# FFN input sums for the first half moved from GpSimd to the Vector engine, with the Vector order reworked around the mix-to-FFN seam

A Trainium2 kernel in raw Bass, reviewed for correctness before it was run.

## The reference

~~~python
import jax, jax.numpy as jnp
from jax import lax
import numpy as np
D_MODEL = 1024
BATCH = 1
SEQ = 2048
DEPTH = 1
MIX_WIDTH = D_MODEL
RET_HEADS = 8
RET_WIDTH = MIX_WIDTH // 2
RET_V_DIM = RET_WIDTH // RET_HEADS
RET_QK_DIM = RET_V_DIM // 2
RET_CHUNK = 128
RET_ROT_BASE = 10000.0
ATT_HEADS = 8
ATT_WIDTH = MIX_WIDTH - RET_WIDTH
ATT_HEAD_DIM = ATT_WIDTH // ATT_HEADS
DILATED_PATTERNS = ((128, 1), (512, 4), (2048, 16))
ATT_BLOCK = 128
ROPE_THETA = 500000.0
ROPE_DIM = ATT_HEAD_DIM // 4
D_FF = -(-8 * D_MODEL // (3 * 256)) * 256
RMS_EPS = 1e-6
GN_EPS = 1e-5
PROJ_SPLITS = (RET_HEADS * RET_QK_DIM, RET_HEADS * RET_QK_DIM, RET_WIDTH, RET_WIDTH,
               ATT_WIDTH, ATT_WIDTH, ATT_WIDTH)
PROJ_WIDTH = sum(PROJ_SPLITS)
kernel_name = 'hybrid_retention_dilated_attn_block'
def rms_norm(x, g):
    xf = x.astype(jnp.float32)
    y = xf * lax.rsqrt(jnp.mean(xf * xf, axis=-1, keepdims=True) + RMS_EPS)
    return (y * g.astype(jnp.float32)).astype(x.dtype)
def apply_rotary(x, pos, inv_freq):
    rot = 2 * inv_freq.shape[0]
    ang = pos.astype(jnp.float32)[:, :, None] * inv_freq[None, None, :]
    cos = jnp.cos(ang)[:, :, None, :]
    sin = jnp.sin(ang)[:, :, None, :]
    xr = x[..., :rot].astype(jnp.float32)
    x1, x2 = xr[..., :rot // 2], xr[..., rot // 2:]
    out = jnp.concatenate([x1 * cos - x2 * sin, x1 * sin + x2 * cos], axis=-1).astype(x.dtype)
    return jnp.concatenate([out, x[..., rot:]], axis=-1)
def retention_branch(q, k, v, g, pos):
    B, S, H, dk = q.shape
    dv = v.shape[-1]
    inv_freq = 1.0 / (RET_ROT_BASE ** jnp.linspace(0.0, 1.0, dk // 2, dtype=jnp.float32))
    q = apply_rotary(q, pos, inv_freq)
    k = apply_rotary(k, pos, inv_freq) * (dk ** -0.5)
    C = RET_CHUNK
    N = S // C
    log_g = jnp.log1p(-jnp.exp2(-5.0 - jnp.arange(H, dtype=jnp.float32)))
    idx = jnp.arange(C, dtype=jnp.float32)
    diff = idx[:, None] - idx[None, :]
    inner_decay = jnp.where(diff >= 0, jnp.exp(log_g[:, None, None] * jnp.maximum(diff, 0.0)), 0.0)
    q_decay = jnp.exp(log_g[:, None] * (idx + 1.0)[None, :])
    k_decay = jnp.exp(log_g[:, None] * (C - 1.0 - idx)[None, :])
    chunk_decay = jnp.exp(log_g * C)
    qc = q.reshape(B, N, C, H, dk)
    kc = k.reshape(B, N, C, H, dk)
    vc = v.reshape(B, N, C, H, dv)
    scores = jnp.einsum('bnchd,bnmhd->bnhcm', qc, kc) * inner_decay
    inner = jnp.einsum('bnhcm,bnmhe->bnche', scores, vc)
    kv = jnp.einsum('bnchd,hc,bnche->nbhde', kc, k_decay, vc)
    def step(state, kv_i):
        return chunk_decay[None, :, None, None] * state + kv_i, state
    _, prev_states = lax.scan(step, jnp.zeros((B, H, dk, dv), dtype=kv.dtype), kv)
    cross = jnp.einsum('bnchd,nbhde,hc->bnche', qc, prev_states, q_decay)
    out = (inner + cross).reshape(B, S, H, dv).astype(jnp.float32)
    mu = jnp.mean(out, axis=-1, keepdims=True)
    var = jnp.mean(jnp.square(out - mu), axis=-1, keepdims=True)
    out = ((out - mu) * lax.rsqrt(var + GN_EPS)).astype(v.dtype)
    return (out * jax.nn.silu(g)).reshape(B, S, H * dv)
def dilated_pattern(q, k, v, window, dilation):
    B, S, H, D = q.shape
    Lc = S // dilation
    wc = window // dilation
    nb = -(-Lc // ATT_BLOCK)
    Lp = nb * ATT_BLOCK
    def to_classes(t):
        return t.reshape(B, Lc, dilation, H, D).transpose(0, 2, 3, 1, 4)
    qc = jnp.pad(to_classes(q), ((0, 0), (0, 0), (0, 0), (0, Lp - Lc), (0, 0)))
    qb = qc.reshape(B, dilation, H, nb, ATT_BLOCK, D)
    kv_pad = ((0, 0), (0, 0), (0, 0), (ATT_BLOCK, Lp - Lc), (0, 0))
    kb = jnp.pad(to_classes(k), kv_pad).reshape(B, dilation, H, nb + 1, ATT_BLOCK, D)
    vb = jnp.pad(to_classes(v), kv_pad).reshape(B, dilation, H, nb + 1, ATT_BLOCK, D)
    kcat = jnp.concatenate([kb[:, :, :, :-1], kb[:, :, :, 1:]], axis=-2)
    vcat = jnp.concatenate([vb[:, :, :, :-1], vb[:, :, :, 1:]], axis=-2)
    s = jnp.einsum('brhnqd,brhnkd->brhnqk', qb, kcat).astype(jnp.float32) * (D ** -0.5)
    a = jnp.arange(ATT_BLOCK)
    kk = jnp.arange(2 * ATT_BLOCK)
    blk = jnp.arange(nb)
    dist = ATT_BLOCK + a[:, None] - kk[None, :]
    key_idx = blk[:, None] * ATT_BLOCK - ATT_BLOCK + kk[None, :]
    mask = ((dist >= 0) & (dist <= wc))[None, :, :] & (key_idx >= 0)[:, None, :]
    s = jnp.where(mask, s, -jnp.inf)
    m = jnp.max(s, axis=-1, keepdims=True)
    p = jnp.exp(s - m)
    den = jnp.sum(p, axis=-1)
    o = jnp.einsum('brhnqk,brhnkd->brhnqd', p.astype(v.dtype), vcat).astype(jnp.float32) / den[..., None]
    lse = m[..., 0] + jnp.log(den)
    o = o.reshape(B, dilation, H, Lp, D)[:, :, :, :Lc].transpose(0, 3, 1, 2, 4).reshape(B, S, H, D)
    lse = lse.reshape(B, dilation, H, Lp)[:, :, :, :Lc].transpose(0, 3, 1, 2).reshape(B, S, H)
    return o, lse
def dilated_attention_branch(q, k, v, pos):
    B, S, H, D = q.shape
    inv_freq = ROPE_THETA ** (-jnp.arange(0, ROPE_DIM, 2, dtype=jnp.float32) / ROPE_DIM)
    q = apply_rotary(q, pos, inv_freq)
    k = apply_rotary(k, pos, inv_freq)
    outs, lses = [], []
    for window, dilation in DILATED_PATTERNS:
        o, lse = dilated_pattern(q, k, v, window, dilation)
        outs.append(o)
        lses.append(lse)
    w = jax.nn.softmax(jnp.stack(lses, axis=0), axis=0)
    out = jnp.sum(w[..., None] * jnp.stack(outs, axis=0), axis=0)
    return out.astype(v.dtype).reshape(B, S, H * D)
def setup_inputs(seed: int = 0) -> dict:
    key = jax.random.key(seed)
    ks = jax.random.split(key, 12)
    def gain(k):
        return 1.0 + 0.05 * jax.random.normal(k, (DEPTH, D_MODEL), jnp.float32)
    x = jax.random.normal(ks[0], (BATCH, SEQ, D_MODEL), jnp.float32)
    offsets = jax.random.randint(ks[1], (BATCH, 1), 0, 4096, dtype=jnp.int32)
    positions = (jnp.arange(SEQ, dtype=jnp.int32)[None, :] + offsets).astype(jnp.int32)
    w_in = jax.random.normal(ks[2], (DEPTH, D_MODEL, PROJ_WIDTH), jnp.float32) * D_MODEL ** -0.5
    w_out = jax.random.normal(ks[3], (DEPTH, MIX_WIDTH, D_MODEL), jnp.float32) * MIX_WIDTH ** -0.5
    w_gate = jax.random.normal(ks[4], (DEPTH, D_MODEL, D_FF), jnp.float32) * D_MODEL ** -0.5
    w_up = jax.random.normal(ks[5], (DEPTH, D_MODEL, D_FF), jnp.float32) * D_MODEL ** -0.5
    w_down = jax.random.normal(ks[6], (DEPTH, D_FF, D_MODEL), jnp.float32) * D_FF ** -0.5
    return {'x': x, 'positions': positions, 'w_in': w_in, 'w_out': w_out,
            'g_pre_mix': gain(ks[7]), 'g_post_mix': gain(ks[8]),
            'g_pre_ffn': gain(ks[9]), 'g_post_ffn': gain(ks[10]),
            'w_gate': w_gate, 'w_up': w_up, 'w_down': w_down}
def reference(x, positions, w_in, w_out, g_pre_mix, g_post_mix, g_pre_ffn, g_post_ffn, w_gate, w_up, w_down):
    B, S, _ = x.shape
    split_idx = list(np.cumsum(PROJ_SPLITS)[:-1])
    for l in range(DEPTH):
        h = rms_norm(x, g_pre_mix[l])
        proj = h @ w_in[l]
        rq, rk, rv, rg, aq, ak, av = jnp.split(proj, split_idx, axis=-1)
        ret = retention_branch(rq.reshape(B, S, RET_HEADS, RET_QK_DIM),
                               rk.reshape(B, S, RET_HEADS, RET_QK_DIM),
                               rv.reshape(B, S, RET_HEADS, RET_V_DIM),
                               rg.reshape(B, S, RET_HEADS, RET_V_DIM), positions)
        att = dilated_attention_branch(aq.reshape(B, S, ATT_HEADS, ATT_HEAD_DIM),
                                       ak.reshape(B, S, ATT_HEADS, ATT_HEAD_DIM),
                                       av.reshape(B, S, ATT_HEADS, ATT_HEAD_DIM), positions)
        mix = jnp.concatenate([ret, att], axis=-1) @ w_out[l]
        x = x + rms_norm(mix, g_post_mix[l])
        h = rms_norm(x, g_pre_ffn[l])
        f = (jax.nn.silu(h @ w_gate[l]) * (h @ w_up[l])) @ w_down[l]
        x = x + rms_norm(f, g_post_ffn[l])
    return x
_drawn_inputs = setup_inputs
def setup_inputs(seed=0):
    import zlib
    import numpy as np
    out = dict(_drawn_inputs(seed))
    spreads = {}
    factors = {}
    for name, (base, spread) in spreads.items():
        noise = np.random.default_rng([zlib.crc32(name.encode()), seed]).standard_normal(out[name].shape)
        drawn = base * np.exp(spread * noise) if base else spread * noise
        out[name] = __import__('jax').numpy.asarray(drawn.astype(out[name].dtype))
    for name, factor in factors.items():
        out[name] = (out[name] * factor).astype(out[name].dtype)
    return out
~~~

## The kernel before

This version passed the check below.

Parts that the change does not touch are left out, as marked.

~~~python
import math
from contextlib import ExitStack
import concourse.bass as bass
from concourse import mybir
F32 = mybir.dt.float32
F32R = mybir.dt.float32r
I32 = mybir.dt.int32
ACT = mybir.ActivationFunctionType
ALU = mybir.AluOpType
AX = mybir.AxisListType
P = 128
SEQ = 2048
DM = 1024
KT = DM // P
CHUNKS = SEQ // P
GROUP = 512
GROUPS = SEQ // GROUP
RET_HEADS, RET_DK, RET_DV = 8, 32, 64
ATT_HEADS, ATT_D = 8, 64
RET_QK = RET_HEADS * RET_DK
WIDTH = RET_HEADS * RET_DV
PROJ = 2 * RET_QK + 5 * WIDTH
RQ, RK, RV, RG = 0, RET_QK, 2 * RET_QK, 2 * RET_QK + WIDTH
AQ = RG + WIDTH
AK, AV = AQ + WIDTH, AQ + 2 * WIDTH
ROPE = ATT_D // 4
D_FF = 2816
PATTERNS = (1, 4, 16)
RMS_EPS, GN_EPS = 1e-6, 1e-5
NEG = -1e30
AO_W = 2 * ATT_D + 4
class Mem:
# ... lines 33 to 35 left out
    def sb(self, name, shape, dt=F32, side="left"):
        return self.ctx.enter_context(self.nc.sbuf_tensor(f"{self.phase}_{name}", shape, dt, side=side))
    def ps(self, name, shape, dt=F32):
        return self.ctx.enter_context(self.nc.psum_tensor(f"{self.phase}_psum_{name}", shape, dt))
    def sem(self, name):
        self.given.append(self.nc.alloc_semaphore(f"{self.phase}_{name}"))
# ... lines 42 to 51 left out
SECTIONS = ((RG // 256, 1, "silu"), (RQ // 256, 2, "ret"), (AQ // 256, 4, "att"), (RG // 256 + 1, 1, "silu"))
QK_DMAS = 12
HALVES = (slice(0, GROUP), slice(GROUP, SEQ))
VALUE_LOADS = 3 * CHUNKS // 4
FRAME = 8192
FRAMES = 1664
AREA = FRAMES + 17 * FRAME
# ... lines 59 to 81 left out
def project(nc, D, first):
    pairs = sum(n for _, n, _ in SECTIONS)
    NR, NX, NS = 4, 2, 4
    C_ADDED = 2
    SWAP = {"ret": [(i + RET_DK // 2) % RET_DK for i in range(RET_DK)],
            "att": [(i + ROPE // 2) % ROPE if i < ROPE else i for i in range(32)]}
    with ExitStack() as ctx:
# ... lines 89 to 112 left out
        LATE = (QK_DMAS - 2, QK_DMAS - 1, 2 * QK_DMAS - 2, 2 * QK_DMAS - 1)
# ... lines 114 to 136 left out
        VALUES = 2 * CHUNKS
# ... lines 138 to 144 left out
        with nc.Block() as block:
# ... lines 146 to 249 left out
            def _(dve):
                def split_tile(pos, s):
# ... lines 252 to 254 left out
                    dve.wait_ge(hi_split, t + 1)
                    nc.vector.tensor_tensor(w_lo[s][:], w_raw[s][:], w_hi[s][:].bitcast(F32), ALU.subtract).then_inc(split, 1)
                def split_v_w(i, ks):
                    for k in ks:
                        dve.wait_ge(v_hi_split, KT * i + k + 1)
                        nc.vector.tensor_tensor(v_lo[i][:, k], v_raw[i][:, k], v_hi[i][:, k].bitcast(F32),
                                                ALU.subtract).then_inc(v_split, 1)
                def mean(c):
                    x = c % NS
                    dve.wait_ge(summed, c + 1)
                    nc.vector.tensor_scalar(meansq[:, x:x + 1], sumsq[:, x:x + 1], 1.0 / DM, RMS_EPS,
                                            ALU.mult, ALU.add).then_inc(meaned, 1)
                def norm(c):
# ... lines 268 to 271 left out
                    nc.vector.scalar_tensor_tensor(xn[:, c % 2, :], xin[:, c % NX, :], rstd[:, x:x + 1], gain[:],
                                                   ALU.mult, ALU.mult).then_inc(normed, 1)
                def low(c):
                    t = bass.ts(c, P)
                    dve.wait_ge(h_hi_done, c + 1)
                    nc.vector.tensor_tensor(hT_lo[:, :, t], tp[:, c % 2], hT_hi[:, :, t].bitcast(F32), ALU.subtract).then_inc(h_lo_done, 1)
                def centre(c):
                    n = CHUNKS + c
# ... lines 280 to 322 left out
                def lows(pos, i):
                    a = 8 * (pos - ATT0) + i
                    dve.wait_ge(hi_done, a + 1)
                    nc.vector.tensor_tensor(lo[:, i % 2, :], rows[:, i % NR, :], hi[:, i % 2, :].bitcast(F32), ALU.subtract).then_inc(lo_done, 1)
                    dve.wait_ge(lo_done, a + 1)
                    dve.sem_inc(row_free[i % NR], 16)
# ... lines 329 to 418 left out
            def _(act):
# ... lines 420 to 424 left out
                def square(c):
# ... lines 426 to 429 left out
                    if c >= NS:
                        act.wait_ge(meaned, c - NS + 1)
                    nc.scalar.activation(xn[:, c % 2, :], xin[:, c % NX, :], ACT.Square, accum_out=sumsq[:, x:x + 1]).then_inc(summed, 1)
                def high_v_w(i, ks):
                    for k in ks:
# ... lines 435 to 490 left out
            def _(pool):
# ... lines 492 to 498 left out
                def then(instruction):
                    step[0] += 1
                    instruction.then_inc(angle_step, 1)
                    pool.wait_ge(angle_step, step[0])
                MAGIC = 1.5 * 2.0 ** 23
                pool.wait_ge(late_consts, 48)
# ... lines 505 to 543 left out
def attention(nc, D, bank, first, mixed):
    blocks = attention_blocks()
    NB = len(blocks)
    NU = ATT_HEADS // 2
    ALL = NU * NB
    SCALE = ATT_D ** -0.5
    NS, AHEAD, TURNED, KEPT = 3, 4, 3, 6
    QUAD = 4
    QUADS = ALL // QUAD
    RING = 16
    SUMS, LEAST = (0, 2 * ATT_D + 1), 2 * ATT_D + 2
    NEAR = CHUNKS
# ... lines 556 to 578 left out
    C_SCORED, C_PERMUTED = 1, 1
# ... lines 580 to 696 left out
    def vector(dve):
# ... lines 698 to 715 left out
        LIFT, OUT = 8, 11
# ... lines 717 to 800 left out
WIDE = FRAMES + 22 * FRAME
MOVED = {0: 8, 1: 9, 2: 10, 3: 11, 8: 17, 9: 18, 10: 19, 11: 20, 14: 1, 16: 2, 17: 0, 18: 14, 19: 16, 20: 3}
def frame(n, offset=0):
    return FRAMES + MOVED.get(n, n) * FRAME + offset
NARROW = WIDE + 47104
def mix(nc, D, ident, bank):
    NU = 2
    HU = RET_HEADS // NU
    SCALE = ATT_D ** -0.5
    QW = ATT_HEADS // 2 * AO_W
    ROOT = DM ** -0.5
# ... lines 812 to 860 left out
    S = {n: m.sem(n) for n in names}
# ... lines 862 to 865 left out
    CONSTS = 3
    bounds = {}
    LAG_MIX, LAG_OUT, LAG_H = 1, 2, 3
    AHEAD_OF_H = 2
    FIRST, LAST = LAG_H + 1, CHUNKS - 2
    def steps(eng, step, then=None):
        for c in range(FIRST):
            step(c, c % 2, lambda lag, c=c: 0 <= c - lag < CHUNKS)
# ... lines 874 to 923 left out
    def square_y(act, d):
        act.wait_ge(S["y_done"], d + 1)
        nc.scalar.activation(row_squares[:, 0, GROUP:], y_ps[:, 1, :], ACT.Square, scale=ROOT,
                             accum_out=ssq[:, 1:2]).then_inc(S["y_sq"], 1)
# ... lines 928 to 981 left out
    def early_gpsimd(pool):
        nc.gpsimd.memset(minus_half[:], -0.5).then_inc(S["half_set"], 1)
        for k in range(KT):
            pool.wait_ge(S["w_hi_split"], k + 1)
            nc.gpsimd.tensor_tensor(w_lo[:, k, :], w_out[:, k, :], w_hi[:, k, :].bitcast(F32),
                                    ALU.subtract).then_inc(S["w_split"], 1)
            if k == 0:
                nc.gpsimd.memset(state[:, 0], 0.0).then_inc(S["zeroed"], 1)
        pool.wait_ge(S["consts"], 16 * CONSTS)
        decayed(pool, 0, 0)
    def sync(sp, fed):
        def taken():
            sp.sem_inc(S["waited"], 1)
# ... lines 995 to 1001 left out
        sp.dma_start(gain_ffn[:], D["g_pre_ffn"].broadcast_to([P, DM])).then_inc(gains_loaded, 16)
        def step(c, s, on):
            more = on(0) and later(c) and (not isinstance(c, int) or c + 1 < CHUNKS)
            if more:
# ... lines 1006 to 1024 left out
    def tensor(pe):
        def step(c, s, on):
            def turn_mix():
                d = c - LAG_MIX
# ... lines 1029 to 1126 left out
        def out_half(half, s, ks):
# ... lines 1128 to 1131 left out
            if ks[-1] == KT - 1:
                last.then_inc((S["y0_done"], S["y_done"])[half], 1)
        steps(pe, step)
    def vector(dve, fed):
        dve.wait_ge(S["consts"], 16 * CONSTS)
        def step(c, s, on):
            def lowest_parts():
                a = att_in[:, s].rearrange("p a (u n) -> p a u n", n=AO_W)
                lowest = a[:, :, :, 2 * (ATT_D + 1):AO_W]
                three = lambda t: t[:].rearrange("p a (u h) -> p a u h", h=2)
                wait_loaded(dve, att_loaded[s], c, s, 2)
                nc.vector.tensor_reduce(att_low[:].rearrange("p (u h) -> p u h", h=2), lowest.rearrange("p a u h -> p u h a"),
# ... lines 1144 to 1147 left out
                least = att_low[:].rearrange("p (u h) -> p u h", h=2).unsqueeze(1).broadcast_to([P, 3, 4, 2])
                nc.vector.tensor_tensor(three(weight), lowest, least, ALU.subtract).then_inc(S["differed"], 1)
            def weights():
                a = att_in[:, s].rearrange("p a (u n) -> p a u n", n=AO_W)
                sums = a[:, :, :, 0:2 * (ATT_D + 1):2 * ATT_D + 1]
                three = lambda t: t[:].rearrange("p a (u h) -> p a u h", h=2)
                dve.wait_ge(S["exped"], c + 1)
                nc.vector.tensor_tensor(three(scaled_sum), three(weight), sums, ALU.mult).then_inc(S["dens_done"], 1)
# ... lines 1156 to 1182 left out
            def variance():
# ... lines 1184 to 1186 left out
                nc.vector.tensor_scalar(stat[:, 2, :], stat[:, 2, :], 1.0 / RET_DV, GN_EPS, ALU.mult, ALU.add).then_inc(S["var_done"], 1)
            opening = isinstance(c, int) and c < LAG_OUT
            if on(LAG_H):
                make_x1(dve, c - LAG_H, 1 - s)
                if isinstance(c, int) and c == CHUNKS + 1:
                    fed["after_x1"](dve)
            if on(LAG_MIX):
                if opening:
# ... lines 1195 to 1213 left out
            if on(LAG_MIX):
# ... lines 1215 to 1221 left out
                nc.vector.tensor_tensor(mT_lo[1 - s][:, 4:8, :], tp[:, 4:8, :], mT_hi[1 - s][:, 4:8, :].bitcast(F32),
                                        ALU.subtract).then_inc(S["lo_a"], 1)
                dve.wait_ge(S["hi_a"], d + 1)
                nc.vector.tensor_tensor(mT_lo[1 - s][:, 0:4, :], mixT[:], mT_hi[1 - s][:, 0:4, :].bitcast(F32),
                                        ALU.subtract).then_inc(S["lo_b"], 1)
            if isinstance(c, int) and c == CHUNKS:
                fed["ahead_of_lift"](dve)
            if on(LAG_OUT):
                if isinstance(c, int) and c == LAG_OUT:
                    dve.wait_ge(gains_loaded, 32)
                lift_y(dve, c - LAG_OUT, 0)
            if on(0):
                states()
                if later(c):
                    variance()
        steps(dve, step, lambda c: fed["sum_early"](dve, c))
    def scalar(act, fed):
        def step(c, s, on):
            def square_o():
                act.wait_ge(S["output"], 2 * c + 2)
                if later(c):
                    act.wait_ge(S["var_sum"], c)
                nc.scalar.activation(squares[:], o_ps[:], ACT.Square).then_inc(S["squared"], 1)
            opening = isinstance(c, int) and c < LAG_OUT
            if opening:
                square_o()
# ... lines 1248 to 1260 left out
                                     accum_out=ssq[:, 0:1]).then_inc(S["y_sq"], 1)
            if on(LAG_MIX):
                d = c - LAG_MIX
                act.wait_ge(S["mix_turned"], d + 1)
                if not isinstance(c, int) or d > 1:
                    act.wait_ge(S["y_done"], d - 1)
                nc.scalar.activation(mT_hi[1 - s][:, 4:8, :], tp[:, 4:8, :], ACT.Copy).then_inc(S["hi_b"], 1)
                act.wait_ge(S["gated"], d + 1)
                nc.scalar.activation(mT_hi[1 - s][:, 0:4, :], mixT[:], ACT.Copy).then_inc(S["hi_a"], 1)
            if on(0):
                if not opening:
                    square_o()
            if on(LAG_H):
                copy_h(act, c - LAG_H)
        steps(act, step, lambda c: fed["round_early"](act, c))
    def gpsimd(pool, fed):
        pool.wait_ge(S["half_set"], 1)
        def root_o(d):
            pool.wait_ge(S["var_done"], d + 1)
            nc.gpsimd.tensor_tensor(stat[:, 3, :], stat[:, 2, :], minus_half[:], ALU.pow).then_inc(S["rooted"], 1)
        def step(c, s, on):
            opening = isinstance(c, int) and c < LAG_OUT
            if opening:
                decayed(pool, c + 1, 1 - s)
                if c == 0:
                    root_o(0)
            if on(LAG_H):
                root_y(pool, c - LAG_H)
            if on(LAG_MIX) and not opening:
                root_o(c - LAG_MIX)
            if on(LAG_H):
                root_x(pool, c - LAG_H)
            if on(0):
                pool.wait_ge(S["weighted"], c + 1)
                if not isinstance(c, int) or c > 1:
                    pool.wait_ge(S["mix_turned"], c - 1)
                for p in range(3):
                    four = lambda t: t.rearrange("p (u h) d -> p u h d", h=2)
                    part = att_in[:, s, p, :].rearrange("p (u n) -> p u n", n=AO_W)[:, :, 1:1 + 2 * ATT_D]
                    part = part.rearrange("p u (h d) -> p u h d", h=2)
                    w = weight[:, p, :].rearrange("p (u h) -> p u h", h=2).unsqueeze(3).broadcast_to([P, 4, 2, ATT_D])
                    nc.gpsimd.tensor_tensor(four(parts[:, s, p]), part, w,
                                            ALU.mult).then_inc(S["parted"], 1)
                pool.wait_ge(S["parted"], 3 * c + 2)
                nc.gpsimd.tensor_tensor(parts[:, s, 0], parts[:, s, 0], parts[:, s, 1], ALU.add).then_inc(S["parts_a"], 1)
                pool.wait_ge(S["parts_a"], c + 1)
                pool.wait_ge(S["parted"], 3 * c + 3)
                nc.gpsimd.tensor_tensor(parts[:, s, 0], parts[:, s, 0], parts[:, s, 2], ALU.add).then_inc(S["att_done"], 1)
                if not opening and (not isinstance(c, int) or c + 1 < CHUNKS):
                    decayed(pool, c + 1, 1 - s)
        steps(pool, step, lambda c: fed["spread_early"](pool, c))
    bounds.update({"sync": sync, "tensor": tensor, "vector": vector, "scalar": scalar, "gpsimd": gpsimd, "sems": S, "early_gpsimd": early_gpsimd,
            "early_sync": early_sync, "early_vector": early_vector, "store_x1": store_x1, "store_h": store_h, "turn_h": turn_h, "make_x1": make_x1, "make_h2": make_h2,
            "square_y": square_y, "square_x": square_x, "copy_h": copy_h, "root_y": root_y, "root_x": root_x,
            "x1_stored": x1_stored, "h_stored": h_stored})
    return bounds
def ffn(nc, D, bank, mixed):
    PW = 2 * P
    PARTS = D_FF // PW
    HALVES = 2
    HALF = SEQ // HALVES
    KH = KT // 2
    BLOCKS = 2 * PARTS
    ALL = HALVES * BLOCKS
    FT = D_FF // P
    PAIRS = FT // 2
    TOKENS = CHUNKS // 2
    NP = 7
    P1, P2, P6, P5, P7, P4, P3 = range(NP)
    C11, C12, C21, C22 = range(4)
    TURN = {C11: 1, C22: 2, C21: 3, C12: 4}
    ROOT = DM ** -0.5
    m = Mem(nc, None, "ff")
    S = mixed["sems"]
    def place(name, shape, at, dt=F32):
        return nc.alloc_sbuf_tensor_at(f"ff_{name}", shape, dt, offset=at)
    LO_AT, HI_AT = (3, 16, 20, 17, 14, 13, 0), (19, 21, 4, 5, 6, 7, 8)
    b_hi = [place(f"b_hi{i}", [P, KH, GROUP], frame(HI_AT[i]), F32R) for i in range(NP)]
    b_lo = [place(f"b_lo{i}", [P, KH, GROUP], frame(LO_AT[i]), F32R) for i in range(NP)]
    b_sum = [place(f"b_sum{i}", [P, KH, GROUP], frame(LO_AT[i])) for i in range(NP)]
    b12, b22 = place("b12", [P, KH, GROUP], frame(12)), place("b22", [P, KH, GROUP], frame(15))
    b_diff = place("b_diff", [P, KH, GROUP], frame(11))
    raw = [place("raw0", [P, KT, PW], frame(18)), place("raw1", [P, KT, PW], frame(1))]
# ... lines 1344 to 1368 left out
    X, Y, Z = ([bank[:, n, :] for n in two] for two in ((2, 5), (3, 0), (4, 1)))
    ORDER = (6, 7, 2, 3, 4, 5, 0, 1)
    half_set, waited = m.sem("half_set"), m.sem("waited")
    b_loaded = m.sems("b_loaded", 4)
    summed, diff_done = m.sem("summed"), m.sem("diff_done")
    b_hi_done, b_lo_done = m.sem("b_hi_done"), m.sem("b_lo_done")
    raw_loaded = m.sems("raw_loaded", 2)
# ... lines 1376 to 1389 left out
    PRODUCTS = (P1, P5, P6, P4, P7, P3, P2)
    TILES = len(PRODUCTS) * TOKENS
    SUMMED = (P5, P6, P4, P7)
    COPIED = 2
    PAIRS_OF = ((0, 1), (2, 3), (4, 5), (6, 7), (8,), (9,), (10,), ())
    AHEAD = 2
    B11, B12, B21, B22 = ((row, col) for row in range(2) for col in range(2))
    PARTS_OF = {P1: (B11,), P5: (B12, B11), P6: (B22,), P4: (B21,), P7: (B22, B12), P3: (B22,), P2: (B21,)}
    FINALS = {34 + 3 * n // 2: n for n in range(TOKENS)}
# ... lines 1399 to 1420 left out
    def started(n):
        return not isinstance(n, int) or n > 0
    def weight(i, s):
        near, far = slice(0, KH), slice(KH, KT)
# ... lines 1425 to 1429 left out
    def load_b(sp, half, q):
        tile = (b_sum[P1][:], b_sum[P2][:], b12[:] if half else b_sum[P7][:], b22[:])[q]
        kh, t = q % 2, half * HALF + q // 2 * GROUP
        src = D["h"][kh * DM // 2:(kh + 1) * DM // 2, t:t + GROUP].rearrange("(k p) t -> p k t", p=P)
        sp.dma_start(tile, src).then_inc(b_loaded[q], 16)
    def unsplit(i, half):
        if i == P3:
            return b22[:]
        if half and i in (P5, P7):
            return {P5: b12, P7: b_diff}[i][:]
        return b_sum[i][:]
    def load_early(sp, c):
        if c == CHUNKS - 2:
            sp.wait_ge(mixed["h_stored"], 16 * CHUNKS // HALVES)
            load_b(sp, 0, 0)
            load_raw(sp, "w_gate", 0, 0)
# ... lines 1446 to 1449 left out
    def sync(sp):
# ... lines 1451 to 1526 left out
        mixed["store_h"](sp, CHUNKS - 1)
        sp.wait_ge(mixed["h_stored"], 16 * CHUNKS)
        sp.wait_ge(mixed["x1_stored"], 16 * CHUNKS)
        for half in range(HALVES):
            at = half * PARTS
            part(at, half, True, False)
            sp.wait_ge(diff_done, half + 1)
            sp.wait_ge(b_lo_done, NP * half + NP)
            if half == 0:
# ... lines 1536 to 1580 left out
    def tensor(pe):
# ... lines 1582 to 1594 left out
        def turn(n, s, first, last):
            J = (n - s) // 2 if isinstance(n, int) else None
# ... lines 1597 to 1686 left out
    def high_b(act, i, half):
        act.wait_ge(*{P1: (b_loaded[0], 16 * half + 16), P2: (b_loaded[1], 16 * half + 16), P6: (summed, 3 * half + 2),
                      P5: (summed, 3 * half + 1), P7: (diff_done, half + 1), P4: (summed, 3 * half + 3),
                      P3: (b_loaded[3], 16 * half + 16)}[i])
        if half:
            act.wait_ge(done[i], BLOCKS)
        nc.scalar.activation(b_hi[i][:], unsplit(i, half), ACT.Copy).then_inc(b_hi_done, 1)
    def round_early(act, c):
        if c == CHUNKS - 1:
# ... lines 1696 to 1704 left out
    def scalar(act):
# ... lines 1706 to 1739 left out
        def turn(n, s, first, last):
# ... lines 1741 to 1759 left out
            if not last:
                act.wait_ge(done[P2], n + 1)
                high(act, P2, n + 1, 1 - s)
            closing = isinstance(n, int) and n == BLOCKS - 1
            if s:
                if closing:
# ... lines 1766 to 1772 left out
            if not first and s:
                act.wait_ge(c12_done, n)
                silu(n - 1, C12, gated[:, C12, :])
            if last:
                high_down(act, 0, 3)
# ... lines 1778 to 1795 left out
            if not last:
                high(act, P7, n + 1, 1 - s)
            if isinstance(n, int) and n == ALL - 2:
                high_act(act, 0)
                for k in range(3):
# ... lines 1801 to 1847 left out
    def gpsimd(pool):
        nc.gpsimd.memset(minus_half[:], -0.5).then_inc(half_set, 1)
        mixed["root_y"](pool, CHUNKS - 1)
        mixed["root_x"](pool, CHUNKS - 1)
        pool.wait_ge(half_set, 1)
        for n in range(CHUNKS):
            pool.wait_ge(meaned, n + 1)
            nc.gpsimd.tensor_tensor(ssq[:, n % 2, 1:2], ssq[:, n % 2, 1:2], minus_half[:], ALU.pow).then_inc(rooted, 1)
    def low(dve, i, n, s):
        dve.wait_ge(w_hi_done[i], n + 1)
        nc.vector.tensor_tensor(w_lo[:, i], weight(i, s), w_hi[:, i].bitcast(F32), ALU.subtract).then_inc(w_lo_done[i], 1)
    def sum_down(dve, o, k):
        i = PRODUCTS[o]
# ... lines 1861 to 1870 left out
        if i in (P5, P7):
            nc.vector.tensor_tensor((down_sum[k] if i == P5 else raw)[:], raw[:], down_other[k % 4][:], ALU.subtract).then_inc(down_summed, 1)
        elif i == P6:
            nc.vector.tensor_tensor(down_sum[k][:], raw[:], down_sum[k][:], ALU.subtract).then_inc(down_summed, 1)
        else:
            nc.vector.tensor_tensor(raw[:], raw[:], down_sum[k][:], ALU.subtract).then_inc(down_summed, 1)
    def low_down(dve, o, k):
        of = down_sum[k] if PRODUCTS[o] in (P5, P6) else down_raw[o % 2][k]
        dve.wait_ge(down_hi_done, PAIRS * o + k + 1)
        nc.vector.tensor_tensor(down_lo[o % 2][k][:], of[:], down_hi[o % 2][k][:].bitcast(F32), ALU.subtract).then_inc(down_lo_done, 1)
    def low_act(dve, t):
        dve.wait_ge(act_hi_done, t + 1)
        nc.vector.tensor_tensor(act_lo[t % 3][:], act_raw[t % 3][:], act_hi[t % 3][:].bitcast(F32), ALU.subtract).then_inc(act_lo_done, 1)
    def low_b(dve, i, half):
        dve.wait_ge(b_hi_done, NP * half + i + 1)
        nc.vector.tensor_tensor(b_lo[i][:], unsplit(i, half), b_hi[i][:].bitcast(F32),
                                ALU.subtract).then_inc(b_lo_done, 1)
    def add_three(dve, n, s):
        old = {i: weight(i, s) for i in range(NP)}
        dve.wait_ge(raw_loaded[s], 8 * (n - s) + 16)
        nc.vector.tensor_tensor(old[P5], old[P7], old[P4], ALU.add).then_inc(sums_done, 1)
        dve.wait_ge(sums_done, 4 * n + 1)
        nc.vector.tensor_tensor(old[P7], old[P1], old[P7], ALU.subtract).then_inc(sums_done, 1)
        nc.vector.tensor_tensor(old[P6], old[P5], old[P1], ALU.subtract).then_inc(sums_done, 1)
    def add_fourth(dve, n, s):
        dve.wait_ge(sums_done, 4 * n + 3)
        nc.vector.tensor_tensor(weight(P3, s), weight(P2, s), weight(P6, s), ALU.subtract).then_inc(sums_done, 1)
    def add_weights(dve, n, s):
        add_three(dve, n, s)
        add_fourth(dve, n, s)
    def first_sum(dve, half):
        dve.wait_ge(b_loaded[0], 16 * half + 16)
        dve.wait_ge(b_loaded[2], 16 * half + 16)
        dve.wait_ge(diff_done, 2)
        nc.vector.tensor_tensor(unsplit(P5, half), b12[:], b_sum[P1][:], ALU.subtract).then_inc(summed, 1)
    def second_sum(dve, half):
        dve.wait_ge(summed, 3 * half + 1)
        dve.wait_ge(b_loaded[3], 16 * half + 16)
        if half:
            dve.wait_ge(done[P6], BLOCKS)
        nc.vector.tensor_tensor(b_sum[P6][:], b22[:], unsplit(P5, half), ALU.subtract).then_inc(summed, 1)
    def third_sum(dve, half):
        dve.wait_ge(summed, 3 * half + 2)
        dve.wait_ge(b_loaded[1], 16 * half + 16)
        if half:
            dve.wait_ge(done[P4], BLOCKS)
        nc.vector.tensor_tensor(b_sum[P4][:], b_sum[P2][:], b_sum[P6][:], ALU.subtract).then_inc(summed, 1)
    def ahead_of_lift(dve):
        add_fourth(dve, 0, 0)
        low(dve, P1, 0, 0)
    def spread_early(pool, c):
        if c == CHUNKS:
            pool.wait_ge(b_loaded[0], 16)
            pool.wait_ge(b_loaded[2], 16)
            nc.gpsimd.tensor_tensor(b_sum[P5][:], b_sum[P7][:], b_sum[P1][:], ALU.subtract).then_inc(summed, 1)
            pool.wait_ge(summed, 1)
            pool.wait_ge(b_loaded[3], 16)
            nc.gpsimd.tensor_tensor(b_sum[P7][:], b22[:], b_sum[P7][:], ALU.subtract).then_inc(diff_done, 1)
    def sum_early(dve, c):
        if c == CHUNKS - 1:
            add_three(dve, 0, 0)
        elif c == CHUNKS:
            dve.wait_ge(summed, 1)
            low_b(dve, P1, 0)
        elif c == CHUNKS + 1:
            dve.wait_ge(S["y_done"], CHUNKS - 1)
            third_sum(dve, 0)
            low(dve, P2, 0, 0)
            low_b(dve, P2, 0)
            low(dve, P6, 0, 0)
    def after_x1(dve):
        second_sum(dve, 0)
    def vector(dve):
        def add_acts(n):
            at = {c: up[:, c, :] for c in range(4)}
            to = [a_sum[:, i, :] for i in range(4)]
            dve.wait_ge(mul_done, 2 * n + 4)
            if started(n):
                for i in (P5, P7, P6, P3):
                    dve.wait_ge(stored[i], 8 * n)
            nc.vector.tensor_tensor(to[0], at[C12], at[C22], ALU.add).then_inc(a_sum_done, 1)
            nc.vector.tensor_tensor(to[1], at[C11], at[C12], ALU.subtract).then_inc(a_sum_done, 1)
            dve.wait_ge(a_sum_done, 2 * n + 1)
            nc.vector.tensor_tensor(to[2], to[0], at[C11], ALU.subtract).then_inc(a_sum_done, 1)
            dve.wait_ge(a_sum_done, 2 * n + 3)
            nc.vector.tensor_tensor(to[3], at[C21], to[2], ALU.subtract).then_inc(a_sum_done, 1)
        def merge(n, s, c):
            wait, snap, i, of, counted = {C11: (P2, 1, 0, Z, c11_done), C12: (P3, 2, 1, Y, c12_done),
                                          C22: (P5, 3, 2, Y, c22_done)}[c]
            dve.wait_ge(done[wait], n + 1)
            dve.wait_ge(snapped, 3 * n + snap)
            if s and started(n - 1):
                if c == C12:
                    dve.wait_ge(a_sum_done, 2 * (n - 1))
                else:
# ... lines 1966 to 1974 left out
            dve.wait_ge(silu_done, 2 * (n - 1) + TURN[C21])
            if started(n - 1):
                dve.wait_ge(stored[P2], 8 * (n - 1))
            nc.vector.tensor_tensor(up[:, C21, :], X[1], gated[:, C21, :], ALU.mult).then_inc(mul_done, 1)
        def begin(half):
            if half == 0:
                mixed["make_x1"](dve, CHUNKS - 1, 1)
                low_b(dve, P6, 0)
        def first_turn():
            low(dve, P5, 0, 0)
            low_b(dve, P5, 0)
            mixed["make_h2"](dve, CHUNKS - 1)
            low(dve, P7, 0, 0)
            low_b(dve, P7, 0)
            low(dve, P1, 1, 1)
            dve.wait_ge(S["h_turned"], CHUNKS)
            dve.wait_ge(mixed["x1_stored"], 16 * CHUNKS)
            merge(0, 0, C11)
            low_b(dve, P4, 0)
            low(dve, P4, 0, 0)
            low(dve, P2, 1, 1)
            merge(0, 0, C22)
            low_b(dve, P3, 0)
            low(dve, P3, 0, 0)
            dve.wait_ge(mixed["h_stored"], 16 * CHUNKS)
            add_weights(dve, 1, 1)
            for i in (P6, P5, P7):
                low(dve, i, 1, 1)
        def turn(n, s, first, last):
            if isinstance(n, int) and n == 0:
                first_turn()
                return
            closing = isinstance(n, int) and n == BLOCKS - 1
            opening = isinstance(n, int) and n == BLOCKS
            if isinstance(n, int) and n == BLOCKS - 2:
                for q in (2, 3):
                    dve.wait_ge(b_loaded[q], 32)
                nc.vector.tensor_tensor(b_diff[:], b22[:], b12[:], ALU.subtract).then_inc(diff_done, 1)
            if not last:
                low(dve, P1, n + 1, 1 - s)
            if opening:
                low_b(dve, P4, 1)
            if not first and not s:
                direct(n - 1)
            if not last:
                add_weights(dve, n + 1, 1 - s)
            low(dve, P4, n, s)
            merge(n, s, C11)
            if not last:
                low(dve, P2, n + 1, 1 - s)
            if not first:
                merge(n - 1, 1 - s, C12)
            low(dve, P3, n, s)
            if not s and not first:
                add_acts(n - 2)
            if last:
                low_down(dve, 0, 3)
                low_down(dve, 0, 4)
            if opening:
                low_b(dve, P3, 1)
                add_acts(n - 2)
            if closing:
                first_sum(dve, 1)
                low_b(dve, P1, 1)
                second_sum(dve, 1)
            if not last:
                for i in (P6, P5) if closing else (P6, P5, P7):
                    low(dve, i, n + 1, 1 - s)
            merge(n, s, C22)
            if isinstance(n, int) and n == ALL - 2:
                low_act(dve, 0)
                for k in range(3):
# ... lines 2047 to 2050 left out
        def close(half):
            n = half * BLOCKS + BLOCKS - 1
            if half == 0:
                third_sum(dve, 1)
                low_b(dve, P2, 1)
                direct(n)
                low_b(dve, P6, 1)
                low(dve, P7, n + 1, 0)
                low_b(dve, P5, 1)
                merge(n, 1, C12)
                low_b(dve, P7, 1)
            else:
                direct(n)
                low_down(dve, 0, 7)
                merge(n, 1, C12)
                for k in range(8, PAIRS):
                    low_down(dve, 0, k)
# ... lines 2068 to 2115 left out
                lift(t - 1)
            if o + 1 < len(PRODUCTS):
                for k in PAIRS_OF[n]:
                    sum_down(dve, o + 1, k)
            if 2 < t + AHEAD < TILES:
                low_act(dve, t + AHEAD)
            if o + 1 < len(PRODUCTS):
                for k in PAIRS_OF[n]:
                    low_down(dve, o + 1, k)
            if t in FINALS:
                if FINALS[t] < TOKENS:
                    by_gain(FINALS[t], 1)
                finish(FINALS[t])
    return {"sync": sync, "tensor": tensor, "vector": vector, "scalar": scalar, "gpsimd": gpsimd,
            "load_early": load_early, "round_early": round_early, "sum_early": sum_early, "after_x1": after_x1,
            "ahead_of_lift": ahead_of_lift, "spread_early": spread_early}
INPUTS = ["x", "positions", "w_in", "w_out", "g_pre_mix", "g_post_mix", "g_pre_ffn", "g_post_ffn",
          "w_gate", "w_up", "w_down"]
def tensors(nc, aps, given=()):
    D = {"x": aps["in_x"][0], "positions": aps["in_positions"]}
    if "out" in aps:
        D["out"] = aps["out"][0]
    for n in ("w_in", "w_out", "w_gate", "w_up", "w_down"):
        D[n] = aps[f"in_{n}"][0]
    for n in ("g_pre_mix", "g_post_mix", "g_pre_ffn", "g_post_ffn"):
        D[n] = aps[f"in_{n}"]
    for n in aps:
        if n.startswith("const_"):
            D[n[6:]] = aps[n]
    for n, shape in (("projT", (PROJ, SEQ)), ("att_out", (3, SEQ, ATT_HEADS // 2 * AO_W)), ("v_att", (SEQ, WIDTH)), ("v_ret", (SEQ, WIDTH)), ("x1", (SEQ, DM)), ("h", (DM, SEQ)),
                     ("a_parts", (7, SEQ // P // 2, P, D_FF // P // 2, P))):
        if n in aps:
            D[n] = aps[n]
        else:
            D[n] = nc.dram_tensor(n, shape, F32, kind="Internal").ap()
    for n in ("rot_hi", "rot_lo"):
        D[n] = aps[n] if n in aps else nc.dram_tensor(n, (2 * WIDTH, SEQ), F32, kind="Internal").ap()
    return D
def build(nc, aps):
    D = tensors(nc, aps)
    with ExitStack() as ctx:
        with ExitStack() as right:
            m = Mem(nc, ctx, "at")
            first = {"ctx": right, "ident": m.sb("ident", [P, P])}
            for name, n in (("small", 88), ("mask", 2 * P)):
                first[name] = right.enter_context(nc.sbuf_tensor(name, [P, n], F32, side="right"))
# ... lines 2162 to 2165 left out
        nc.clear_and_free_semaphores(spent)
        mixed = mix(nc, D, first["ident"], bank)
        spent = attention(nc, D, bank, first, mixed)
        nc.clear_and_free_semaphores(spent)
        fed = ffn(nc, D, bank, mixed)
        with nc.Block() as block:
            @block.sync
            def _(sp):
                mixed["sync"](sp, fed)
                fed["sync"](sp)
            @block.tensor
            def _(pe):
                mixed["tensor"](pe)
                fed["tensor"](pe)
            @block.vector
            def _(dve):
                mixed["vector"](dve, fed)
                fed["vector"](dve)
            @block.scalar
            def _(act):
                mixed["scalar"](act, fed)
                fed["scalar"](act)
            @block.gpsimd
            def _(pool):
                mixed["gpsimd"](pool, fed)
                fed["gpsimd"](pool)
def constants():
    import numpy as np
    c = {"ident": np.eye(P, dtype=np.float32)}
    a, k = np.arange(P)[:, None], np.arange(P)[None, :]
    c["mask"] = np.where(np.concatenate([k >= a, k <= a], 1), 0.0, NEG).astype(np.float32)
    f = np.float32(500000.0) ** (-np.arange(0, ROPE, 2, dtype=np.float32) / np.float32(ROPE))
    att = np.zeros((ATT_D, 2), np.float32)
    att[:ROPE, 0] = np.tile(f, 2)
    att[:ROPE, 1] = np.repeat([-1.0, 1.0], ROPE // 2)
    f = np.float32(1.0) / np.float32(10000.0) ** np.linspace(0, 1, RET_DK // 2, dtype=np.float32)
    ret = np.stack([np.tile(f, 2), np.repeat([-1.0, 1.0], RET_DK // 2)], 1).astype(np.float32)
    c["rotation"] = np.concatenate([np.tile(att, (P // ATT_D, 1)), np.tile(ret, (P // RET_DK, 1))], 1)
    log_g = np.log1p(-np.exp2(-5.0 - np.arange(RET_HEADS, dtype=np.float32))).astype(np.float32).reshape(2, 4)
    i = np.arange(P, dtype=np.float32)
# ... lines 2206 to 2214 left out
def kernel(**inputs):
# ... lines 2216 to 2221 left out
    aps = {n: nc.dram_tensor(n, a.shape, mybir.dt.from_np(a.dtype), kind="ExternalInput").ap() for n, a in arrays.items()}
    aps["out"] = nc.dram_tensor("out", (1, SEQ, DM), F32, kind="ExternalOutput").ap()
# ... lines 2224 to 2227 left out
~~~

## The change

The early Strassen-Winograd sums of the first token half leave GpSimd, the slower engine for two-input elementwise work, and run on the Vector engine. `first_sum` moves ahead of the lift, and the P7 difference follows `second_sum` after `make_x1`. The third sum moves into the first FFN turn, where its result is first needed. The C12 merge of block 0 is pulled forward in turn 1 so that its PSUM bank and the following silu are released sooner.

~~~diff
--- before.py
+++ after.py
@@ -1272,9 +1272,9 @@
                     square_o()
             if on(LAG_H):
                 copy_h(act, c - LAG_H)
         steps(act, step, lambda c: fed["round_early"](act, c))
-    def gpsimd(pool, fed):
+    def gpsimd(pool):
         pool.wait_ge(S["half_set"], 1)
         def root_o(d):
             pool.wait_ge(S["var_done"], d + 1)
             nc.gpsimd.tensor_tensor(stat[:, 3, :], stat[:, 2, :], minus_half[:], ALU.pow).then_inc(S["rooted"], 1)
@@ -1307,9 +1307,9 @@
                 pool.wait_ge(S["parted"], 3 * c + 3)
                 nc.gpsimd.tensor_tensor(parts[:, s, 0], parts[:, s, 0], parts[:, s, 2], ALU.add).then_inc(S["att_done"], 1)
                 if not opening and (not isinstance(c, int) or c + 1 < CHUNKS):
                     decayed(pool, c + 1, 1 - s)
-        steps(pool, step, lambda c: fed["spread_early"](pool, c))
+        steps(pool, step)
     bounds.update({"sync": sync, "tensor": tensor, "vector": vector, "scalar": scalar, "gpsimd": gpsimd, "sems": S, "early_gpsimd": early_gpsimd,
             "early_sync": early_sync, "early_vector": early_vector, "store_x1": store_x1, "store_h": store_h, "turn_h": turn_h, "make_x1": make_x1, "make_h2": make_h2,
             "square_y": square_y, "square_x": square_x, "copy_h": copy_h, "root_y": root_y, "root_x": root_x,
             "x1_stored": x1_stored, "h_stored": h_stored})
@@ -1900,10 +1900,11 @@
         add_fourth(dve, n, s)
     def first_sum(dve, half):
         dve.wait_ge(b_loaded[0], 16 * half + 16)
         dve.wait_ge(b_loaded[2], 16 * half + 16)
-        dve.wait_ge(diff_done, 2)
-        nc.vector.tensor_tensor(unsplit(P5, half), b12[:], b_sum[P1][:], ALU.subtract).then_inc(summed, 1)
+        if half:
+            dve.wait_ge(diff_done, 2)
+        nc.vector.tensor_tensor(unsplit(P5, half), b12[:] if half else b_sum[P7][:], b_sum[P1][:], ALU.subtract).then_inc(summed, 1)
     def second_sum(dve, half):
         dve.wait_ge(summed, 3 * half + 1)
         dve.wait_ge(b_loaded[3], 16 * half + 16)
         if half:
@@ -1915,32 +1916,23 @@
         if half:
             dve.wait_ge(done[P4], BLOCKS)
         nc.vector.tensor_tensor(b_sum[P4][:], b_sum[P2][:], b_sum[P6][:], ALU.subtract).then_inc(summed, 1)
     def ahead_of_lift(dve):
-        add_fourth(dve, 0, 0)
-        low(dve, P1, 0, 0)
-    def spread_early(pool, c):
-        if c == CHUNKS:
-            pool.wait_ge(b_loaded[0], 16)
-            pool.wait_ge(b_loaded[2], 16)
-            nc.gpsimd.tensor_tensor(b_sum[P5][:], b_sum[P7][:], b_sum[P1][:], ALU.subtract).then_inc(summed, 1)
-            pool.wait_ge(summed, 1)
-            pool.wait_ge(b_loaded[3], 16)
-            nc.gpsimd.tensor_tensor(b_sum[P7][:], b22[:], b_sum[P7][:], ALU.subtract).then_inc(diff_done, 1)
+        first_sum(dve, 0)
     def sum_early(dve, c):
         if c == CHUNKS - 1:
             add_three(dve, 0, 0)
         elif c == CHUNKS:
-            dve.wait_ge(summed, 1)
+            add_fourth(dve, 0, 0)
+            low(dve, P1, 0, 0)
             low_b(dve, P1, 0)
         elif c == CHUNKS + 1:
-            dve.wait_ge(S["y_done"], CHUNKS - 1)
-            third_sum(dve, 0)
             low(dve, P2, 0, 0)
             low_b(dve, P2, 0)
             low(dve, P6, 0, 0)
     def after_x1(dve):
         second_sum(dve, 0)
+        nc.vector.tensor_tensor(b_sum[P7][:], b22[:], b_sum[P7][:], ALU.subtract).then_inc(diff_done, 1)
     def vector(dve):
         def add_acts(n):
             at = {c: up[:, c, :] for c in range(4)}
             to = [a_sum[:, i, :] for i in range(4)]
@@ -1986,8 +1978,9 @@
             mixed["make_h2"](dve, CHUNKS - 1)
             low(dve, P7, 0, 0)
             low_b(dve, P7, 0)
             low(dve, P1, 1, 1)
+            third_sum(dve, 0)
             dve.wait_ge(S["h_turned"], CHUNKS)
             dve.wait_ge(mixed["x1_stored"], 16 * CHUNKS)
             merge(0, 0, C11)
             low_b(dve, P4, 0)
@@ -2011,8 +2004,11 @@
                     dve.wait_ge(b_loaded[q], 32)
                 nc.vector.tensor_tensor(b_diff[:], b22[:], b12[:], ALU.subtract).then_inc(diff_done, 1)
             if not last:
                 low(dve, P1, n + 1, 1 - s)
+            second = isinstance(n, int) and n == 1
+            if second:
+                merge(0, 0, C12)
             if opening:
                 low_b(dve, P4, 1)
             if not first and not s:
                 direct(n - 1)
@@ -2021,9 +2017,9 @@
             low(dve, P4, n, s)
             merge(n, s, C11)
             if not last:
                 low(dve, P2, n + 1, 1 - s)
-            if not first:
+            if not first and not second:
                 merge(n - 1, 1 - s, C12)
             low(dve, P3, n, s)
             if not s and not first:
                 add_acts(n - 2)
@@ -2127,9 +2123,9 @@
                     by_gain(FINALS[t], 1)
                 finish(FINALS[t])
     return {"sync": sync, "tensor": tensor, "vector": vector, "scalar": scalar, "gpsimd": gpsimd,
             "load_early": load_early, "round_early": round_early, "sum_early": sum_early, "after_x1": after_x1,
-            "ahead_of_lift": ahead_of_lift, "spread_early": spread_early}
+            "ahead_of_lift": ahead_of_lift}
 INPUTS = ["x", "positions", "w_in", "w_out", "g_pre_mix", "g_post_mix", "g_pre_ffn", "g_post_ffn",
           "w_gate", "w_up", "w_down"]
 def tensors(nc, aps, given=()):
     D = {"x": aps["in_x"][0], "positions": aps["in_positions"]}
@@ -2186,9 +2182,9 @@
                 mixed["scalar"](act, fed)
                 fed["scalar"](act)
             @block.gpsimd
             def _(pool):
-                mixed["gpsimd"](pool, fed)
+                mixed["gpsimd"](pool)
                 fed["gpsimd"](pool)
 def constants():
     import numpy as np
     c = {"ident": np.eye(P, dtype=np.float32)}
~~~

## The check

The check is the build for the chip, then a run in the instruction-level simulator with its race detector on. The run must end, and the outputs must be finite and agree with the reference within bounds. The ways it can end:

A. it passes
B. a data race: two accesses to the same memory (SBUF, PSUM or DRAM) that nothing orders, a PSUM bank conflict among them
C. a semaphore race: a wait that different increments can meet, or an increment or clear that is not ordered with a wait and can change what the wait sees
D. deadlock or hang: instructions wait on each other for ever, whether the build finds the cycle, the simulator stops, or the run times out
E. NaN or inf turns up in an output or on the way
F. wrong values: finite, but they differ from the reference by more than the check allows
G. a read of memory that was never written or still holds another tile's data, or an access out of bounds
H. the build refuses the kernel: no space, an operand or instruction that the hardware rules do not allow, or a check of the builder such as low-precision accumulation
I. the chip stops the program with an error

## The review, before the run

**Vector order after the change, half 0**
- c=15: `add_three`.
- c=16: `first_sum`, lift, `add_fourth`, `low(P1)`, `low_b(P1)`.
- c=17: `make_x1(14)`, `second_sum`, the P7 difference, lift, `low(P2)`, `low_b(P2)`, `low(P6)`.
- `begin`: `make_x1(15)`, `low_b(P6)`.
- `first_turn`: `low(P5)`, `low_b(P5)`, `make_h2`, `low(P7)`, `low_b(P7)`, `low(P1,1,1)`, `third_sum(0)`.

**Least trusted: `third_sum(dve, 0)` in `first_turn`.**
- It computes `b_sum[P4] = b_sum[P2] - b_sum[P6]`.
- `b_lo` and `b_sum` are both placed at `frame(LO_AT[i])` with the same shape: P2 at frame(16), P6 at frame(20).
- For half 0 `unsplit` returns `b_sum[i]` for P2 and P6, so `low_b` works in place there and replaces the sum with its residue after rounding.
- Both `low_b(dve, P2, 0)` and `low_b(dve, P6, 0)` now precede `third_sum(0)`. It therefore reads lo(B21) - lo(P6) instead of B21 - P6.
- The P4 operand becomes almost zero, which spoils C21 for the first 1024 tokens.
- The old code ran `third_sum(0)` before `low_b(P2, 0)`. `close(0)` still runs `third_sum(1)` before `low_b(P2, 1)` and `low_b(P6, 1)`.

**Is that read ordered after the write?**
- `third_sum` waits for `summed >= 2` (from `second_sum`) and `b_loaded[1] >= 16`. Both predate `low_b(P6, 0)`, and nothing on Vector waits for `b_lo_done >= 3`.
- Waits in between are `w_hi_done[P5]`, `b_hi_done >= 4`, `x_sq`, the root and `h_turned >= 15` for `make_h2`, `w_hi_done[P7]`, `b_hi_done >= 5` and `w_hi_done[P1] >= 2`. The waits for `w_hi_done[P5]`, `b_hi_done >= 4`, `w_hi_done[P7]` and `b_hi_done >= 5` are met by ScalarE work that needs at most P1 of block 0 or `make_x1(15)`, both ahead of `low_b(P6)`.
- A hidden chain through `copy_h(15)` could order it. The explicit `dve.wait_ge(S["h_turned"], CHUNKS)` just afterwards suggests that no such chain exists yet.
- For P2, `make_x1(15)` followed by its square, root and `make_h2` probably gives an order.
- The kernel treats same-engine read-after-write as needing a semaphore even across other instructions: `add_acts` waits for `mul_done` and `a_sum_done`, `add_three` for `sums_done`. The Trainium skill's Vector engine page agrees, for two consecutive Vector instructions, that program order alone does not make such a read safe.
- The detector is thus likely to object at this read before any output is compared. If it accepts program order, the numbers fail.

**Counts**
- `summed` for half 0 is 1 (`first_sum`), 2 (`second_sum`), 3 (`third_sum`). `high_b` expects 1, 2 and 3 for P5, P6 and P4. Safe.
- `diff_done` is 1 from `after_x1` and 2 from turn BLOCKS-2. `first_sum(1)` waits for 2, now under `if half`. Safe.
- `sums_done` still gives `add_fourth` its 3.

**Other buffers**
- `b_sum[P7]` is read by `first_sum`, then overwritten in place after `second_sum` has waited for `summed >= 1`. Safe.
- `low_b(P1, 0)` overwrites `b_sum[P1]` after `first_sum` read it. This is a same-engine write-after-read, the same pattern as `third_sum(1)` then `low_b(P2, 1)` in the passing version.
- `b_sum[P5]` is written after the `lo_a` and `lo_b` work of chunk 15, when Vector should know at least what GpSimd knew there.
- Dropping the `y_done` wait is covered by the lift of chunk 15.

**Deadlock**
- `high_b(P4, 0)` waits for `summed >= 3`, which now follows `low(P1, 1, 1)`. This hangs only if ScalarE runs `high_b(P4)` before `high(P1, 1, 1)`. The Vector order, which ScalarE seems to mirror, suggests otherwise, but those lines are hidden.
- `first_sum` waits for loads that need h chunks 0 to 7.
- `merge(0, 0, C12)` in turn 1 waits for `done[P3] >= 1` and `snapped >= 2`. Both follow from `first_turn` work, and `not second` prevents a second merge.

**Build and numerics**
- Shapes and dtypes are unchanged, `spread_early` has no remaining caller, and both `gpsimd` signatures match. Every value stays finite.

Chances: A 2%, B 50%, C 1%, D 6%, E 0.5%, F 39%, G 0.5%, H 0.5%, I 0.5%.
Forecast: B

## The result

The version read memory that it had not written, or went out of bounds.

~~~text
RuntimeError: Attempt to read data for sbuf tensor ff_b_sum1_9363 (id: 105) accessed memory that's potentially conflicting with
  - ff_b_lo1_9356 (line 1336, 
~~~

## The repair

A later version passed the same check. Against the failing version:

~~~diff
--- before.py
+++ after.py
@@ -1920,24 +1920,25 @@
         first_sum(dve, 0)
     def sum_early(dve, c):
         if c == CHUNKS - 1:
             add_three(dve, 0, 0)
         elif c == CHUNKS:
             add_fourth(dve, 0, 0)
             low(dve, P1, 0, 0)
             low_b(dve, P1, 0)
         elif c == CHUNKS + 1:
+            dve.wait_ge(S["y_done"], CHUNKS - 1)
+            third_sum(dve, 0)
             low(dve, P2, 0, 0)
             low_b(dve, P2, 0)
             low(dve, P6, 0, 0)
     def after_x1(dve):
         second_sum(dve, 0)
-        nc.vector.tensor_tensor(b_sum[P7][:], b22[:], b_sum[P7][:], ALU.subtract).then_inc(diff_done, 1)
     def vector(dve):
         def add_acts(n):
             at = {c: up[:, c, :] for c in range(4)}
             to = [a_sum[:, i, :] for i in range(4)]
             dve.wait_ge(mul_done, 2 * n + 4)
             if started(n):
                 for i in (P5, P7, P6, P3):
                     dve.wait_ge(stored[i], 8 * n)
             nc.vector.tensor_tensor(to[0], at[C12], at[C22], ALU.add).then_inc(a_sum_done, 1)
@@ -1970,22 +1971,22 @@
             nc.vector.tensor_tensor(up[:, C21, :], X[1], gated[:, C21, :], ALU.mult).then_inc(mul_done, 1)
         def begin(half):
             if half == 0:
                 mixed["make_x1"](dve, CHUNKS - 1, 1)
                 low_b(dve, P6, 0)
         def first_turn():
             low(dve, P5, 0, 0)
             low_b(dve, P5, 0)
             mixed["make_h2"](dve, CHUNKS - 1)
+            nc.vector.tensor_tensor(b_sum[P7][:], b22[:], b_sum[P7][:], ALU.subtract).then_inc(diff_done, 1)
             low(dve, P7, 0, 0)
             low_b(dve, P7, 0)
             low(dve, P1, 1, 1)
-            third_sum(dve, 0)
             dve.wait_ge(S["h_turned"], CHUNKS)
             dve.wait_ge(mixed["x1_stored"], 16 * CHUNKS)
             merge(0, 0, C11)
             low_b(dve, P4, 0)
             low(dve, P4, 0, 0)
             low(dve, P2, 1, 1)
             merge(0, 0, C22)
             low_b(dve, P3, 0)
             low(dve, P3, 0, 0)
~~~

## Which parts matter

Each of these was run through the same check:

- only the part of the repair at lines 1934 to 1934 (from `nc.vector.tensor_tensor(b_sum[P7][:], b22[:], b_sum[P7][:], ALU.subtra`) of the failing version: deadlocked ("DeadlockException: Deadlock detected! / simulate(): machine quiescent with 20 timeline(s) still parked — deadlock: /   core 0 I-11493: parked on SemWait { wait: SyncWait { sync_type: semaphore, id: 188, ant_name: Some("ff_b_lo_done"), wait_mode: sem_ge_imm, wait_value: Some(5), wait_reg: None }, receive_overhead_ns: 12 }")
- only the part of the repair at lines 1979 to 1979 (from `low(dve, P7, 0, 0)`) of the failing version: failed with a data race ("RaceCondition: Single-core race (core 0) / WRITE(ff_b_sum4_9366) without proper synchronization with prior op READ(ff_b_sum4_9366) which is Activation instruction #784, but this WRITE is only synchronized with Activation instructions through #783. / Prior Instruction I-16876 : ACT Activation wait:S[ff_diff_done]>=1 out=[dt.float32r@ff_b_hi4_9352_set:[[2048, 128], [1, 2048]]] in=[dt.float32@ff_b_sum4_9366_set:[[2048, 128], [1, 2048]], 0, 1, 0] func=ActivationFunctionType.Copy  update:S[ff_b_hi_done]++1")
- only the part of the repair at lines 1982 to 1982 (from `third_sum(dve, 0)`) of the failing version: deadlocked ("DeadlockException: Deadlock detected! / simulate(): machine quiescent with 22 timeline(s) still parked — deadlock: /   core 0 I-11522: parked on SemWait { wait: SyncWait { sync_type: semaphore, id: 188, ant_name: Some("ff_b_lo_done"), wait_mode: sem_ge_imm, wait_value: Some(6), wait_reg: None }, receive_overhead_ns: 12 }")
- the repair without its part at lines 1929 to 1929 (from `low(dve, P2, 0, 0)`) of the failing version: deadlocked ("DeadlockException: Deadlock detected! / simulate(): machine quiescent with 22 timeline(s) still parked — deadlock: /   core 0 I-11522: parked on SemWait { wait: SyncWait { sync_type: semaphore, id: 188, ant_name: Some("ff_b_lo_done"), wait_mode: sem_ge_imm, wait_value: Some(6), wait_reg: None }, receive_overhead_ns: 12 }")
- the repair without its part at lines 1934 to 1934 (from `nc.vector.tensor_tensor(b_sum[P7][:], b22[:], b_sum[P7][:], ALU.subtra`) of the failing version: failed with a data race ("RaceCondition: Single-core race (core 0) / WRITE(ff_b_sum4_9366) without proper synchronization with prior op READ(ff_b_sum4_9366) which is Activation instruction #784, but this WRITE is only synchronized with Activation instructions through #783. / Prior Instruction I-16877 : ACT Activation wait:S[ff_diff_done]>=1 out=[dt.float32r@ff_b_hi4_9352_set:[[2048, 128], [1, 2048]]] in=[dt.float32@ff_b_sum4_9366_set:[[2048, 128], [1, 2048]], 0, 1, 0] func=ActivationFunctionType.Copy  update:S[ff_b_hi_done]++1")
- the repair without its part at lines 1979 to 1979 (from `low(dve, P7, 0, 0)`) of the failing version: deadlocked ("DeadlockException: Deadlock detected! / simulate(): machine quiescent with 20 timeline(s) still parked — deadlock: /   core 0 I-11493: parked on SemWait { wait: SyncWait { sync_type: semaphore, id: 188, ant_name: Some("ff_b_lo_done"), wait_mode: sem_ge_imm, wait_value: Some(5), wait_reg: None }, receive_overhead_ns: 12 }")

## Why

**The fault.** `place` lays `b_lo` and `b_sum` on the same bytes: both lists use `frame(LO_AT[i])` with the same shape. With `P1, P2, P6, P5, P7, P4, P3 = range(NP)`, index 1 is P2, so `b_sum1` and `b_lo1` are both at `frame(16)`. For half 0, `unsplit(P2, 0)` returns `b_sum[P2]`, so `low_b(dve, P2, 0)` works in place. It reads the operand through `b_sum[P2]` and writes the rounding residue through `b_lo[P2]`. From then until `load_b` refills them for half 1, those bytes belong to `ff_b_lo1`.

The change moved `third_sum(dve, 0)` from ahead of that call, in `sum_early` at `c == CHUNKS + 1`, into `first_turn`, behind `low(dve, P1, 1, 1)`. It computes `b_sum[P4] = b_sum[P2] - b_sum[P6]`, and its first input is now a tensor whose bytes were rewritten under another name. The simulator refuses exactly that: a read of `ff_b_sum1` conflicting with `ff_b_lo1`.

The second input has the same trouble. `low_b(dve, P6, 0)` in `begin` has already replaced `b_sum[P6]` at `frame(20)`. The values would have been lo(B21) - lo(P6), not B21 - P6.

**What cures it.** Two parts belong together: `third_sum(dve, 0)` put back in `sum_early` ahead of `low_b(dve, P2, 0)` (line 1929), and its removal from `first_turn` (line 1982). At the restored place `second_sum` has already run in `after_x1`, and neither P2 nor P6 has been split. The real sums are read, so this is a cure and not a silenced check.

The runs confirm the reader. With only the removal at 1982, the read error is gone and the run deadlocks on `b_lo_done` at 6. In half 0 the `low_b` calls run P1, P2, P6, P5, P7, P4, P3, so the sixth increment is P4's. `low_b(dve, P4, 0)` needs `high_b` of P4, which waits for `summed` at 3. Only `first_sum` and `second_sum` have counted, and the next increment, `first_sum(dve, 1)`, lies behind that `low_b` in Vector order. The repair without 1929 gives the same deadlock.

**What has nothing to do with it.** Moving the P7 difference from `after_x1` (1934) to behind `make_h2` (1979) is a move in two halves.
- Without either copy, `diff_done` does not reach 1 before turn `BLOCKS - 2`. `high_b` of P7 waits for it, and `low_b(dve, P7, 0)`, earlier in Vector order than that turn, never counts the fifth `b_lo_done`. Both runs lacking the difference deadlock at 5.
- With both copies, the second writes `b_sum4` while `high_b` of P7, released by the first, may be reading it. Vector has waited for `b_hi_done` only up to 4 by then. Both runs with two copies report that race.

These four failures come from half a move. None shows a fault in the `after_x1` placement. In the repair without 1934, that placement ran without complaint up to the extra write.

**Not settled.** The smallest part of this repair that would fit is 1929 together with 1982, leaving the difference in `after_x1`; not run. Whether the restored wait `S["y_done"], CHUNKS - 1` is needed was not tested by itself. The tool message is cut, so any further conflicts it lists are unseen.

## On a chip

It would do harm on a chip: nothing there tracks which tensor name owns the bytes, so `third_sum` would most likely read the residues and give P4 an almost zero operand in half 0, with finite but wrong results. This rests on the code (shared `frame(LO_AT[i])` and the order of the calls); it was not run on a chip.

## The review in hindsight

The review named the cause but chose another letter. It found that `b_lo` and `b_sum` share `frame(LO_AT[i])`, that `low_b` works in place, and that both splits now precede `third_sum(0)`.

The wrong step is "The detector is thus likely to object at this read before any output is compared. If it accepts program order, the numbers fail." For this read it weighed a race or wrong values, and it left 0.5% for G. It did not ask under which name the bytes were last written.

The code answers that. `place` calls `alloc_sbuf_tensor_at` once per name, so `b_lo[1]` and `b_sum[1]` are separate tensors over the same bytes. `low_b` writes through `b_lo` and `third_sum` reads through `b_sum`. Ordered or not, that is a read of data belonging to another tensor.

The race argument also leaned on P6, while the first input is P2, for which the review itself said an order "probably" exists.

Its counts for `summed` and `diff_done` hold up, and they explain the deadlocks of the partial repairs.

## What to carry to other kernels

When a step that reads a buffer is moved later, list every in-place rewrite of that buffer between the old place and the new one, including writes through another tensor name over the same bytes. The simulator refused a read through the old name after a write through the new one here; extra semaphores would not restore the lost values. When moving a step that also counts a semaphore, move it whole: the runs here deadlocked with no copy of the step and, for the P7 difference, raced with two.
